# A change to a kernel

A Trainium2 kernel in raw Bass. Each change is traced through the code before it is run; then its result is given, and at the end why.

## The inputs

From the reference program:

~~~python
D_MODEL = 2048
BATCH = 1
SEQ = 256
DEPTH = 1
CHUNK = 64
Q_BLOCK = 128
MLA_HEADS = 16
QK_NOPE = 128
QK_ROPE = 64
V_HEAD = D_MODEL // MLA_HEADS
Q_LORA = 512
KV_LORA = 256
ROPE_THETA = 10000.0
CONV_CH = 1024
CONV_WIDTH = 31
MEM_LEN = 256
MEM_HEADS = 4
MEM_HEAD_DIM = D_MODEL // MEM_HEADS
D_FF = ((-(-8 * D_MODEL // 3)) + 255) // 256 * 256
N_IN = Q_LORA + KV_LORA + QK_ROPE + 2 * CONV_CH + 2 * D_MODEL
EPS = 1e-6
NEG_INF = -1e30
kernel_name = "hybrid_mla_conformer_gated_block"
_drawn_inputs = setup_inputs
def setup_inputs(seed: int = 0) -> dict:
    key = jax.random.key(seed)
    ks = jax.random.split(key, 32)
    f32 = jnp.float32
    L = DEPTH
    def w(k, shape, fan_in):
        return jax.random.normal(k, shape, f32) * (fan_in ** -0.5)
    def gain(k, shape):
        return 1.0 + 0.02 * jax.random.normal(k, shape, f32)
    def bias(k, shape):
        return 0.02 * jax.random.normal(k, shape, f32)
    x = jax.random.normal(ks[0], (BATCH, SEQ, D_MODEL), f32)
    mem = jax.random.normal(ks[1], (BATCH, MEM_LEN, D_MODEL), f32)
    offset = jax.random.randint(ks[2], (BATCH, 1), 0, 4096, dtype=jnp.int32)
    positions = (offset + jnp.arange(SEQ, dtype=jnp.int32)[None, :]).astype(jnp.int32)
    return {
        "x": x,
        "mem": mem,
        "positions": positions,
        "norm_mix": gain(ks[3], (L, D_MODEL)),
        "w_in": w(ks[4], (L, D_MODEL, N_IN), D_MODEL),
        "b_conv_in": bias(ks[5], (L, 2 * CONV_CH)),
        "norm_cq": gain(ks[6], (L, Q_LORA)),
        "w_uq": w(ks[7], (L, Q_LORA, MLA_HEADS * (QK_NOPE + QK_ROPE)), Q_LORA),
        "norm_ckv": gain(ks[8], (L, KV_LORA)),
        "w_ukv": w(ks[9], (L, KV_LORA, MLA_HEADS * (QK_NOPE + V_HEAD)), KV_LORA),
        "w_dw": w(ks[10], (L, CONV_WIDTH, CONV_CH), CONV_WIDTH),
        "b_dw": bias(ks[11], (L, CONV_CH)),
        "ln_conv_g": gain(ks[12], (L, CONV_CH)),
        "ln_conv_b": bias(ks[13], (L, CONV_CH)),
        "w_pw2": w(ks[14], (L, CONV_CH, D_MODEL), CONV_CH),
        "b_pw2": bias(ks[15], (L, D_MODEL)),
        "w_o": w(ks[16], (L, D_MODEL, D_MODEL), D_MODEL),
        "norm_cross": gain(ks[17], (L, D_MODEL)),
        "norm_mem": gain(ks[18], (L, D_MODEL)),
        "w_q_mem": w(ks[19], (L, D_MODEL, D_MODEL), D_MODEL),
        "w_kv_mem": w(ks[20], (L, D_MODEL, 2 * D_MODEL), D_MODEL),
        "w_o_mem": w(ks[21], (L, D_MODEL, D_MODEL), D_MODEL),
        "norm_ffn": gain(ks[22], (L, D_MODEL)),
        "w_gate": w(ks[23], (L, D_MODEL, D_FF), D_MODEL),
        "w_up": w(ks[24], (L, D_MODEL, D_FF), D_MODEL),
        "w_down": w(ks[25], (L, D_FF, D_MODEL), D_FF),
        "norm_final": gain(ks[26], (D_MODEL,)),
    }
def setup_inputs(seed=0):
    import zlib
    import numpy as np
    out = dict(_drawn_inputs(seed))
    spreads = {}
    factors = {'norm_mix': 6.791,
     'b_conv_in': 7.061,
     'norm_cq': 8.0,
     'norm_ckv': 8.0,
     'b_dw': 3.741,
     'ln_conv_g': 6.968,
     'ln_conv_b': 7.746,
     'b_pw2': 4.701,
     'norm_cross': 8.0,
     'norm_mem': 8.0,
     'norm_ffn': 4.021,
     'norm_final': 2.896}
    for name, (base, spread) in spreads.items():
        noise = np.random.default_rng([zlib.crc32(name.encode()), seed]).standard_normal(out[name].shape)
        drawn = base * np.exp(spread * noise) if base else spread * noise
        out[name] = __import__('jax').numpy.asarray(drawn.astype(out[name].dtype))
    for name, factor in factors.items():
        out[name] = (out[name] * factor).astype(out[name].dtype)
    return out
~~~

## The kernel

This version passes the check below. Parts that the changes do not touch are left out, as marked.

~~~python
import math
from contextlib import ExitStack
import numpy as np
import concourse.bass as bass
from concourse import mybir
F32 = mybir.dt.float32
F32R = mybir.dt.float32r
I32 = mybir.dt.int32
ACT = mybir.ActivationFunctionType
ALU = mybir.AluOpType
AX = mybir.AxisListType
ds = bass.ds
P = 128
TOK = 256
NB = TOK // P
D = 2048
DK = D // P
CH = 512
Q_LORA, KV_LORA, ROPE, NOPE, VH = 512, 256, 64, 128, 128
# ... lines 20 to 22 left out
MEM_HEADS = 4
D_FF = 5632
FK = D_FF // P
EPS = 1e-6
MLA_SCALE = float(NOPE + ROPE) ** -0.5
MEM_SCALE = float(D // MEM_HEADS) ** -0.5
NEG = -1e30
HALF = TOK + P
UQ = 2 * (NOPE + ROPE)
# ... lines 32 to 40 stand in the diff
T_A, T_B, T_C = 0, 16, 48
T_E, T_D, T_F = 144, 208, 224
T_G, T_H, T_I, T_J = 256, 288, 320, 496
# ... lines 44 to 51 stand in the diff
VECS = [("norm_mix", 16), ("norm_cross", 16), ("norm_mem", 16), ("norm_ffn", 16),
        ("b_conv_in", 16), ("norm_cq", 4), ("norm_ckv", 2), ("b_dw", 8), ("ln_conv_g", 8), ("ln_conv_b", 8)]
ROW, _n = {}, 0
for _name, _rows in VECS:
    ROW[_name] = _n
    _n += _rows
NVEC = _n
def program(nc, x, memT, positions, vecs, w_in, w_uq, w_ukv, w_dwT, w_pw2, b_pw2, w_o, w_q_mem, w_kv_mem,
# ... lines 60 to 67 left out
    with ctx:
        def sb(stack, name, shape, dt=F32):
            return stack.enter_context(nc.sbuf_tensor(name, shape, dt))
        def sem(name):
            return ctx.enter_context(nc.semaphore(name))
        ident = sb(ctx, "ident", [P, P])
# ... lines 74 to 83 left out
        key_h = row_r
        stage = sb(ctx, "stage", [P, NB, CH])
# ... lines 86 to 94 left out
        ssum = sb(ctx, "ssum", [P, 8, NB])
# ... lines 96 to 100 left out
        negmax = sb(ctx, "negmax", [P, NB, 2])
        rowsum = sb(ctx, "rowsum", [P, NB, 2])
        rowinv = sb(ctx, "rowinv", [P, NB, 2])
# ... lines 104 to 139 left out
        oT = [sb(middle, f"oT{j}", [P, DK, TOK], F32R) for j in range(2)]
        memKT = sb(middle, "memKT", [P, DK, TOK])
        memV = sb(middle, "memV", [P, NB, D])
        probs_m = sb(middle, "probs_m", [P, NB, TOK])
# ... lines 144 to 146 left out
        x_f = [sb(middle, "x_f", [P, 4, TOK])[:, :, :], row_bc[:, 0:4 * TOK].rearrange("p (k t) -> p k t", t=TOK)]
        memqT = [sb(middle, f"memqT{j}", [P, 4, TOK], F32R) for j in range(2)]
        probs_mT = [sb(middle, f"probs_mT{j}", [P, NB, TOK], F32R) for j in range(2)]
        val_h = [sb(middle, f"val_h{j}", [P, NB, CH], F32R) for j in range(2)]
# ... lines 151 to 159 left out
        sc = ctx.enter_context(nc.psum_tensor("sc", [P, 2, CH], F32))
        ov = ctx.enter_context(nc.psum_tensor("ov", [P, CH], F32))
        xt = ctx.enter_context(nc.psum_tensor("xt", [P, CH], F32))
# ... lines 163 to 168 left out
        stage_full = sem("stage_full")
        turned = sem("turned")
# ... lines 171 to 193 left out
        scores_ready, scores_read = sem("scores_ready"), sem("scores_read")
        max_ready, exp_done = sem("max_ready"), sem("exp_done")
        inv_ready = sem("inv_ready")
        probs_turned, probs_out = sem("probs_turned"), sem("probs_out")
        pv_done, gated_step, branch_a = sem("pv_done"), sem("gated_step"), sem("branch_a")
        conv_step = sem("conv_step")
        ln_turned, bn_step, ln_ready, ln_back, silu_ready, convT_hi, convT_lo = (sem(n) for n in
# ... lines 201 to 206 stand in the diff
            ("m_norm", "m_turned", "m_out", "m_pv", "o_hi", "o_done"))
        key_hi, key_lo, val_hi, val_lo, m_out_hi = (sem(n) for n in
            ("key_hi", "key_lo", "val_hi", "val_lo", "m_out_hi"))
        x_new, x_turned, x_gained, x_hi_out, x_lo_out = (sem(n) for n in
            ("x_new", "x_turned", "x_gained", "x_hi_out", "x_lo_out"))
        silu_done, act_turned, act_hi_out, act_lo_out = (sem(n) for n in
            ("silu_done", "act_turned", "act_hi_out", "act_lo_out"))
# ... lines 214 to 217 left out
        def vcol(name, k):
            return vecT[:, ds(k + ROW[name], 1)] if not isinstance(k, int) else \
                vecT[:, ROW[name] + k:ROW[name] + k + 1]
        def cols(start, n):
            return slice(start, start + n) if isinstance(start, int) else ds(start, n)
# ... lines 223 to 230 left out
        def _(sp):
            def tile(base, t, src, kt, n, ahead=0):
# ... lines 233 to 235 left out
                dst = raw[:, s, 0:kt * n].rearrange("p (k n) -> p k n", k=kt)
                sp.dma_start(dst, src).then_inc(raw_full[s], 16)
            def x_piece(lo, hi, done):
                sp.dma_start(xs[:, :, lo:hi], x_v[:, :, lo:hi]).then_inc(done, 16)
# ... lines 240 to 281 left out
            for b in range(NB):
                for c in range(2, 4):
                    at = slice(c * CH, (c + 1) * CH)
# ... lines 285 to 288 left out
        def _(pe):
            mm = nc.tensor.matmul
# ... lines 291 to 317 left out
            def turn_stage(q, fills):
                pe.wait_ge(stage_full, fills)
                for g in range(2):
                    turn_group(q, g, [stage[:, b, (2 * g + k) * P:(2 * g + k + 1) * P]
                                      for k in range(2) for b in range(NB)])
            def operand_ready(q):
                pe.wait_ge(turned_out[0], q + 1)
                pe.wait_ge(turned_out[1], q + 1)
# ... lines 326 to 487 left out
            def tile_products(base, t, pos, n_tiles, lhs, k0, kt, n, chunk):
# ... lines 489 to 491 left out
                for b in range(NB):
                    if first:
                        pe.wait_ge(acc_free[b], chunk)
                    for k in range(kt):
                        hi = lhs[0][:, k0 + k, b * P:(b + 1) * P]
                        lo = lhs[1][:, k0 + k, b * P:(b + 1) * P]
# ... lines 498 to 552 left out
            def pointwise(c, first):
                for t in range(4):
# ... lines 555 to 557 left out
                    if t == 2 and not first:
                        turn_stage(c + (Q_D - 1), 2 * c + 2 * S_D)
            pointwise(0, True)
            with pe.Fori(1, 4) as c:
# ... lines 562 to 565 left out
            def x_operand(t, done, q):
                if t in (0, 2, 4):
                    pe.wait_ge(x_lo_out, done + t // 2 + 1)
                if t == 6:
                    operand_ready(q)
            for t in range(8):
                if t % 2 == 0:
                    operand_ready(Q_D + t // 2)
                products(T_F, t, 8, mixT, 2 * t, 2, CH, C_F)
                if t == 2:
# ... lines 576 to 635 stand in the diff
                x_operand(t, 3, Q_H)
                products(T_I, t, 8, crossT, 2 * t, 2, CH, C_I)
                if t == 1:
                    turn_stage(Q_H, 2 * (S_H + 4))
            for t in range(8):
                products(T_I + 8, t, 8, crossT, 2 * t, 2, CH, C_I + 1)
            with pe.Fori(1, D_FF // CH) as i:
# ... lines 643 to 652 left out
            def last_tiles(base):
                for b in range(NB):
                    for t in range(20, 24):
# ... lines 656 to 659 left out
                        for k in range(kt):
                            hi, lo = (actT[j][:, k0 + k, b * P:(b + 1) * P] for j in range(2))
# ... lines 662 to 676 left out
        def _(act):
            fn = nc.scalar.activation
            def split_hi(base, t, width=TW):
# ... lines 680 to 683 left out
                fn(w_hi[:, s, 0:width], raw[:, s, 0:width], ACT.Copy).then_inc(hi_done, 1)
            def acc_full(b, chunk, last_tile):
                if b == 0:
                    act.wait_ge(acc0_full, chunk + 1)
                else:
                    act.wait_ge(tile_done, last_tile)
            def turned_hi_part(g, count, dst, gain=None, scale=1.0):
                act.wait_ge(turned, count)
                if gain is None:
                    fn(dst[0].rearrange("p k t -> p (k t)"), tp[:, g, :], ACT.Copy, scale=scale)\
                        .then_inc(turned_hi, 1)
                else:
                    for k in range(2):
                        ins = fn(dst[k], tp[:, g, k * TOK:(k + 1) * TOK], ACT.Copy, scale=gain[k])
                    ins.then_inc(turned_hi, 1)
            def sum_squares(n, norm, b, c, src, scale=None):
# ... lines 700 to 702 left out
                fn(junk[:, 0:src.shape[-1]], src, ACT.Square,
                   accum_out=sq[:, norm, b, cols(c, 1)], **kw).then_inc(square_sum, 1)
            tables = [0]
            def load_table(function):
# ... lines 707 to 709 left out
                fn(table_out[:, :], minus_half[:, 0:1], function).then_inc(table_loaded, 1)
# ... lines 711 to 808 left out
            def queries_out(p, q, first):
# ... lines 810 to 812 left out
                fn(qnT[:, :, :].rearrange("p h t -> p (h t)"), tp[:, 0, :], ACT.Copy).then_inc(turned_out[0], 1)
                act.wait_ge(turned, 2 * q + 2)
                fn(qrT[:, :], tp[:, 1, 0:TOK], ACT.Copy).then_inc(turned_out[1], 1)
            def probs_evicted(p, first):
# ... lines 817 to 819 left out
                fn(probsT[:, :, :], sc[:, :, 0:HALF], ACT.Copy).then_inc(probs_out, 1)
            def exponentials(p):
                act.wait_ge(max_ready, 2 * p + 2)
                for h in range(2):
                    for b, (at, keys) in enumerate(((0, P), (P, TOK))):
                        fn(probs[:, h, at:at + keys], probs[:, h, at:at + keys], ACT.Exp,
                           bias=negmax[:, b, h:h + 1], accum_out=rowsum[:, b, h:h + 1]).then_inc(exp_done, 1)
# ... lines 827 to 833 left out
            def operand_hi(g):
                dst, k0 = mem_rows(g)
# ... lines 836 to 838 left out
            def gate_and_pair(i, nth, parity=0, last=False):
                first = nth == 0
                for t in range(12):
# ... lines 842 to 848 left out
                    if t == 9:
                        if not first:
                            act.wait_ge(turned, 2 * i + (2 * Q_C - 1))
                            act.wait_ge(rope_ready, i)
                        for b in range(NB):
                            acc_full(b, i * 3 + (C_C + 1), i * 12 + (T_C + 10))
                            fn(q_tok[:, b, :, :].rearrange("p h d -> p (h d)"), acc[:, b, 0:UQ], ACT.Copy,
                               scale=rfac[:, R_CQ, b:b + 1]).then_inc(q_ready, 1)
                            act.wait_ge(q_ready, 2 * i + (b + 1))
                            act.sem_inc(acc_free[b], 1)
                    if t == 10:
# ... lines 860 to 863 left out
                        for b, dst in enumerate((knT[:, :, :].rearrange("p h t -> p (h t)"),
                                                 v_pair[parity][:, :, :, :].rearrange("p b h d -> p (b h d)"))):
                            acc_full(b, i * 3 + (C_C + 2), i * 12 + (T_C + 12))
                            fn(dst, acc[:, b, :], ACT.Copy).then_inc(kv_ready, 1)
# ... lines 868 to 871 left out
                    if first and t == 2:
                        act.wait_ge(g_ready, 1)
                        sigmoid_turned(1, Q_B)
# ... lines 875 to 879 left out
                    if not first:
                        attention(t, i, nth)
            act.wait_ge(r_ready, R_CKV + 1)
            gate_and_pair(0, 0)
            gate_and_pair(1, 1, 1)
            gate_and_pair(2, 2, 0)
            with act.Fori(1, 3) as j:
# ... lines 887 to 894 stand in the diff
                    act.wait_ge(stage_full, fills + (b + 1))
                    act.sem_inc(acc_free[b], 1)
            def keys_out(c, q):
                for g in range(2):
                    act.wait_ge(turned, 2 * q + (g + 1))
                    fn(memKT[:, cols(c * 4 + 2 * g, 2), :].rearrange("p k t -> p (k t)"), tp[:, g, :], ACT.Copy)\
                        .then_inc(turned_out[g], 1)
            def values_out(c, chunk, last_tile):
                for b in range(NB):
                    acc_full(b, chunk, last_tile)
                    fn(memV[:, b, cols(c * CH, CH)], acc[:, b, :], ACT.Copy, scale=rfac[:, R_MEM, b:b + 1])\
                        .then_inc(acc_free[b], 1)
# ... lines 907 to 913 stand in the diff
                attention(t, PAIRS, PAIRS)
# ... lines 915 to 921 stand in the diff
                    if second and t == 1:
                        probs_evicted(PAIRS - 1, False)
            key_chunk(1, True)
            with act.Fori(2, 4) as c:
                key_chunk(c, False)
            for t in range(8):
                if t == 7:
                    values_out(0, C_E + 4, T_E + 40)
                split_hi(T_E + 32, t + 4)
                if t == 1:
                    keys_out(3, Q_K + 3)
                if t == 3:
                    load_table(ACT.Silu)
                if t == 5:
                    for j in range(CT):
                        if j % 2 == 0:
                            act.wait_ge(ln_back, j // 2 + 1)
                        bank = (sc[:, 0, :], sc[:, 1, :], ov[:, :], xt[:, :])[j // 2]
                        ins = fn(conv[:, j, :], bank[:, (j % 2) * TOK:(j % 2 + 1) * TOK], ACT.Silu,
                                 scale=vcol("ln_conv_g", j), bias=vcol("ln_conv_b", j)).then_inc(silu_ready, 1)
# ... lines 942 to 967 left out
            def x_squares(c, fills, z, norm):
                for b in range(NB):
                    act.wait_ge(stage_full, fills + (b + 1))
                    sum_squares(z + b, norm, b, c, stage[:, b, :])
            def x_part_hi(c, done, gain):
                act.wait_ge(x_turned, done + 1)
                for k in range(4):
                    ins = fn(x_f[done % 2][:, k, :], x_f[done % 2][:, k, :], ACT.Copy, scale=vcol(gain, c * 4 + k))
                ins.then_inc(x_gained, 1)
                act.wait_ge(x_gained, done + 1)
                fn(crossT[0][:, cols(c * 4, 4), :], x_f[done % 2], ACT.Copy).then_inc(x_hi_out, 1)
            def x_update(c, tile0, done, s0, z0, norm, gain):
                for t in range(8):
# ... lines 981 to 983 left out
                    if t == 7:
                        x_squares(c, 2 * c + 2 * s0, 2 * c + z0, norm)
            for t in range(8):
                split_hi(T_F, t + 4)
                if t == 2:
                    merged_hi(3, None, 2 * (Q_D + 3))
                if t == 7:
# ... lines 991 to 1049 stand in the diff
                x_update(c, T_H, 3, S_H, Z_H, R_FFN, "norm_ffn")
            def silu_out(chunk, last_tile, n):
                if not (isinstance(n, int) and n == 0):
                    act.wait_ge(stage_full, 2 * n + 2 * S_I)
                for b in range(NB):
                    acc_full(b, chunk, last_tile)
                    fn(silu_g[:, b, :], acc[:, b, :], ACT.Silu, scale=rfac[:, R_FFN, b:b + 1])\
# ... lines 1057 to 1059 left out
            def act_hi(n):
                act.wait_ge(act_turned, n + 1)
                fn(actT[0][:, cols(n * 4, 4), :], act_f[:, :, :], ACT.Copy).then_inc(act_hi_out, 1)
# ... lines 1063 to 1090 left out
            for b in range(NB):
# ... lines 1092 to 1095 left out
                for c in range(2):
                    at = slice(c * CH, (c + 1) * CH)
                    fn(xs[:, b, at], xs[:, b, at], ACT.Copy, scale=rfac[:, R_FIN, b:b + 1]).then_inc(y_left, 1)
# ... lines 1099 to 1101 left out
        def _(dve):
            V = nc.vector
            def split_lo(base, t, width=TW):
                s = t % RING
                dve.wait_ge(hi_done, base + (t + 1))
                V.tensor_tensor(w_lo[:, s, 0:width], raw[:, s, 0:width], w_hi[:, s, 0:width].bitcast(F32),
                                ALU.subtract).then_inc(lo_done, 1)
            def acc_full(b, chunk, last_tile):
                if b == 0:
                    dve.wait_ge(acc0_full, chunk + 1)
                else:
                    dve.wait_ge(tile_done, last_tile)
            def turned_lo_part(g, count, dst, gain=None, scale=1.0):
                dve.wait_ge(turned_hi, count)
                if gain is None:
                    V.scalar_tensor_tensor(out=dst[1][0].rearrange("p k t -> p (k t)"), in0=tp[:, g, :], scalar=scale,
                                           in1=dst[0][0].rearrange("p k t -> p (k t)").bitcast(F32),
                                           op0=ALU.mult, op1=ALU.subtract).then_inc(turned_out[g], 1)
                else:
                    for k in range(2):
                        ins = V.scalar_tensor_tensor(out=dst[1][k], in0=tp[:, g, k * TOK:(k + 1) * TOK],
                                                     scalar=gain[k], in1=dst[0][k].bitcast(F32),
                                                     op0=ALU.mult, op1=ALU.subtract)
                    ins.then_inc(turned_out[g], 1)
# ... lines 1126 to 1365 left out
            def merge(c, chunk, before):
                for b in range(NB):
                    dve.wait_ge(acc_free[b], chunk + 1)
                    V.scalar_tensor_tensor(out=stage[:, b, :], in0=gates[:, b, cols(c * CH + D, CH)], scalar=1.0,
                                           in1=stage[:, b, :], op0=ALU.add, op1=ALU.mult).then_inc(pw_step, 1)
                for b in range(NB):
                    dve.wait_ge(pw_step, before + (b + 1))
                    V.tensor_tensor(stage[:, b, :], stage[:, b, :], gates[:, b, cols(c * CH, CH)], ALU.add)\
                        .then_inc(stage_full, 1)
# ... lines 1375 to 1400 left out
            def x_turn(t, done, fills):
                if t == 0:
                    dve.wait_ge(stage_full, fills)
                    if done >= 2:
                        dve.wait_ge(x_lo_out, done - 1)
                for n in range((0, 3, 6, 9, 12, 14, 16, 16)[t], (3, 6, 9, 12, 14, 16, 16, 16)[t]):
                    i, j = n // 4, n % 4
                    src = stage[32 * i:32 * i + 32, :, :].rearrange("p b (k c) -> p b k c", c=P)
                    dst = x_f[done % 2][32 * j:32 * j + 32, :, :].rearrange("p k (b t) -> p b k t", b=NB)
# ... lines 1410 to 1412 left out
            def new_x(b, c, chunk, last_tile, fills, free=None, turns=None, copied=None, squared=None):
                if free is not None:
                    dve.wait_ge(turned, free)
                if turns is not None:
                    dve.wait_ge(x_turned, turns)
                if copied is not None:
                    dve.wait_ge(x_new, copied)
                    dve.wait_ge(square_sum, squared)
                acc_full(b, chunk, last_tile)
                V.tensor_tensor(stage[:, b, :], acc[:, b, :], xs[:, b, cols(c * CH, CH)], ALU.add)\
                    .then_inc(stage_full, 1)
                dve.wait_ge(stage_full, fills + (b + 1))
                dve.sem_inc(acc_free[b], 1)
            dve.wait_ge(x_back, 64)
            for t in range(8):
                for b in range(NB) if t == 6 else ():
                    new_x(b, 0, C_F, T_F + 8, 2 * S_F, 2 * (Q_D + 4))
                split_lo(T_F, t + 4)
                if t == 2:
                    merged_lo(3, H_D + 6)
            for c in range(1, 4):
                for t in range(8):
                    for b in range(NB) if t == 6 else ():
                        new_x(b, c, c + C_F, c * 8 + (T_F + 8), 2 * c + 2 * S_F, turns=c,
# ... lines 1437 to 1503 stand in the diff
                        new_x(b, c, c + C_H, c * 8 + (T_H + 8), 2 * c + 2 * S_H, turns=c + 3,
                              copied=c + 4, squared=2 * c + Z_H)
                    split_lo(c * 8 + T_H, t + 4)
                    x_turn(t, c + 2, 2 * c + 2 * S_H)
            def gated_up(b, n, chunk, last_tile):
                if isinstance(n, int) and n == 0:
                    dve.wait_ge(turned, 2 * (Q_H + 1))
                dve.wait_ge(silu_done, 2 * n + (b + 1))
                acc_full(b, chunk, last_tile)
                V.scalar_tensor_tensor(out=stage[:, b, :], in0=acc[:, b, :], scalar=rfac[:, R_FFN, b:b + 1],
                                       in1=silu_g[:, b, :], op0=ALU.mult, op1=ALU.mult).then_inc(stage_full, 1)
                dve.wait_ge(stage_full, 2 * n + (2 * S_I + b + 1))
                dve.sem_inc(acc_free[b], 1)
            def act_turn(t, n):
                if t == 0:
                    dve.wait_ge(stage_full, 2 * n + (2 * S_I + 2))
                if t < 8:
                    for i, j in ((2 * t // 4, 2 * t % 4), ((2 * t + 1) // 4, (2 * t + 1) % 4)):
                        src = stage[32 * i:32 * i + 32, :, :].rearrange("p b (k c) -> p b k c", c=P)
                        dst = act_f[32 * j:32 * j + 32, :, :].rearrange("p k (b t) -> p b k t", b=NB)
# ... lines 1524 to 1526 left out
                if t == 10:
                    dve.wait_ge(act_hi_out, n + 1)
                    V.tensor_tensor(actT[1][:, cols(n * 4, 4), :], act_f[:, :, :],
                                    actT[0][:, cols(n * 4, 4), :].bitcast(F32), ALU.subtract).then_inc(act_lo_out, 1)
# ... lines 1531 to 1564 left out
            for b in range(NB):
# ... lines 1566 to 1569 left out
                V.tensor_reduce(ssum[:, R_FIN, b:b + 1], sq[:, R_FIN, b, :], AX.X, ALU.add).then_inc(sums_step, 1)
# ... lines 1571 to 1739 left out
~~~

## The check

Each version is built for the chip and then run in the instruction-level simulator with its race detector on. The run must end, and the outputs must be finite and agree with the reference within bounds. A version can fail by a data race, a semaphore race, a deadlock, NaN or inf, wrong values, a read of memory that it has not written, or a refusal by the build. The simulator fills memory that was never written with NaN and refuses most reads of bytes that still belong to an earlier tile.

## Change 1, to the kernel above

~~~diff
--- before.py
+++ after.py
@@ -32,9 +32,6 @@
 RING = 4
 TW = 1024
 EARLY_TAPS = 20
-HEAD_PE = {0: (0,), 2: (1,), 5: (3,), 6: (4,)}
-HEAD_ACT = {0: (0,), 2: (1,), 5: (3,), 6: (4,)}
-HEAD_DVE = {0: (0,), 2: (1,), 3: (2,), 5: (3,), 6: (4,)}
 COL_KV = Q_LORA
 COL_U = Q_LORA + KV_LORA + ROPE
 COL_G = COL_U + 2 * CONV_CH
@@ -44,8 +41,8 @@
 T_END = 592
 C_A, C_B, C_C, C_E, C_D, C_F, C_G, C_H, C_I, C_J = 0, 2, 6, 30, 38, 42, 46, 50, 54, 76
 Q_X, Q_CQ, Q_CKV, Q_B, Q_C, Q_LAST = 0, 4, 5, 6, 7, 14
-Q_K, Q_D, Q_F, Q_G, Q_H = 15, 19, 23, 24, 28
-H_X, H_CQ, H_CKV, H_D, H_F, H_G, H_H = 0, 8, 10, 11, 19, 21, 29
+Q_K, Q_D, Q_F, Q_G, Q_H = 15, 19, 23, 24, 26
+H_X, H_CQ, H_CKV, H_D, H_F, H_G, H_H = 0, 8, 10, 11, 19, 21, 25
 S_A, S_B, S_K, S_D, S_F, S_G, S_H, S_I = 0, 2, 6, 10, 14, 18, 22, 26
 Z_X, Z_CQ, Z_CKV, Z_F, Z_H, Z_J = 0, 8, 10, 12, 20, 28
 R_X, R_CQ, R_CKV, R_MEM, R_LN, R_CROSS, R_FFN, R_FIN = range(8)
@@ -201,6 +198,7 @@
             ("ln_turned", "bn_step", "ln_ready", "ln_back", "silu_ready", "convT_hi", "convT_lo"))
         pw_step = sem("pw_step")
         memv_ready = sem("memv_ready")
+        mq_turned, mq_hi, mq_lo = sem("mq_turned"), sem("mq_hi"), sem("mq_lo")
         m_scores, m_max0, m_max, m_exp, m_inv = (sem(n) for n in
             ("m_scores", "m_max0", "m_max", "m_exp", "m_inv"))
         m_norm, m_turned, m_out, m_pv, o_hi, o_done = (sem(n) for n in
@@ -576,60 +574,80 @@
                     turn_stage(Q_D + 3, 2 * (S_D + 4))
             with pe.Fori(1, 4) as c:
                 x_update(c, T_F, C_F, mixT)
-            def mem_attention(t, h, q):
-                if t == 0:
-                    turn_stage(q, 2 * h + 2 * (S_G + 1))
-                if t == 1:
-                    operand_ready(q)
-                    if not (isinstance(h, int) and h == 0):
-                        pe.wait_ge(m_exp, 2 * h)
-                    pe.wait_ge(key_lo, h + 1)
+            def mem_queries(h):
+                turn_stage(Q_G + h - 2, 2 * (S_G + h + 1))
+            def mem_scores(h):
+                if h < 2:
+                    pe.wait_ge(mq_lo, h + 1)
+                else:
+                    operand_ready(Q_G + h - 2)
+                if h > 0:
+                    pe.wait_ge(m_exp, 2 * h)
+                pe.wait_ge(key_lo, h + 1)
+                for b in range(NB):
+                    for k in range(4):
+                        o = sc[:, 0, b * TOK:(b + 1) * TOK]
+                        hi, lo = (memqT[j][:, k, b * P:(b + 1) * P] for j in range(2))
+                        mm(o, lo, key_h[0][:, k, :], start=k == 0, stop=False)
+                        mm(o, hi, key_h[1][:, k, :], start=False, stop=False)
+                        ins = mm(o, hi, key_h[0][:, k, :], start=False, stop=k == 3)
+                ins.then_inc(m_scores, 1)
+            def mem_probs_turn(h):
+                pe.wait_ge(m_norm, 2 * h + 2)
+                if h > 0:
+                    pe.wait_ge(m_out, h)
+                for kb in range(2):
                     for b in range(NB):
-                        for k in range(4):
-                            o = sc[:, 0, b * TOK:(b + 1) * TOK]
-                            hi, lo = (memqT[j][:, k, b * P:(b + 1) * P] for j in range(2))
-                            mm(o, lo, key_h[0][:, k, :], start=k == 0, stop=False)
-                            mm(o, hi, key_h[1][:, k, :], start=False, stop=False)
-                            ins = mm(o, hi, key_h[0][:, k, :], start=False, stop=k == 3)
-                    ins.then_inc(m_scores, 1)
-                if t == 3:
-                    pe.wait_ge(m_norm, 2 * h + 2)
-                    if not (isinstance(h, int) and h == 0):
-                        pe.wait_ge(m_out, h)
-                    for kb in range(2):
-                        for b in range(NB):
-                            ins = turn(sc[:, 1, (2 * kb + b) * P:(2 * kb + b + 1) * P],
-                                       probs_m[:, b, kb * P:(kb + 1) * P], ident[:, :])
-                    ins.then_inc(m_turned, 1)
-                if t == 4:
-                    pe.wait_ge(m_out, h + 1)
-                    if not (isinstance(h, int) and h == 0):
-                        pe.wait_ge(o_done, 2 * h)
-                    pe.wait_ge(val_lo, h + 1)
-                    for g, bank in enumerate((ov, xt)):
-                        for m in range(2):
-                            for kb in range(2):
-                                o = bank[:, m * TOK:(m + 1) * TOK]
-                                at = slice((2 * g + m) * P, (2 * g + m + 1) * P)
-                                mm(o, val_h[1][:, kb, at], probs_mT[0][:, kb, :], start=kb == 0, stop=False)
-                                mm(o, val_h[0][:, kb, at], probs_mT[1][:, kb, :], start=False, stop=False)
-                                ins = mm(o, val_h[0][:, kb, at], probs_mT[0][:, kb, :], start=False, stop=kb == 1)
-                        ins.then_inc(m_pv, 1)
+                        ins = turn(sc[:, 1, (2 * kb + b) * P:(2 * kb + b + 1) * P],
+                                   probs_m[:, b, kb * P:(kb + 1) * P], ident[:, :])
+                ins.then_inc(m_turned, 1)
+            def mem_values(h):
+                pe.wait_ge(m_out, h + 1)
+                if h > 0:
+                    pe.wait_ge(o_done, 2 * h)
+                pe.wait_ge(val_lo, h + 1)
+                for g, bank in enumerate((ov, xt)):
+                    for m in range(2):
+                        for kb in range(2):
+                            o = bank[:, m * TOK:(m + 1) * TOK]
+                            at = slice((2 * g + m) * P, (2 * g + m + 1) * P)
+                            mm(o, val_h[1][:, kb, at], probs_mT[0][:, kb, :], start=kb == 0, stop=False)
+                            mm(o, val_h[0][:, kb, at], probs_mT[1][:, kb, :], start=False, stop=False)
+                            ins = mm(o, val_h[0][:, kb, at], probs_mT[0][:, kb, :], start=False, stop=kb == 1)
+                    ins.then_inc(m_pv, 1)
             for t in range(8):
                 x_operand(t, 0, Q_F)
                 products(T_G, t, 8, crossT, 2 * t, 2, CH, C_G)
                 if t == 1:
                     turn_stage(Q_F, 2 * (S_F + 4))
-            with pe.Fori(1, 4) as c:
+            for c in range(1, 4):
                 for t in range(8):
                     products(c * 8 + T_G, t, 8, crossT, 2 * t, 2, CH, c + C_G)
-                    for step in HEAD_PE.get(t, ()):
-                        mem_attention(step, c - 1, c + (Q_G - 1))
+                    if c == 3 and t == 0:
+                        mem_queries(2)
+                    if c > 1 and t == 1:
+                        mem_scores(c - 2)
+                    if c > 1 and t == 4:
+                        mem_probs_turn(c - 2)
+                        if c == 3:
+                            mem_scores(2)
+                    if c > 1 and t == 5:
+                        mem_values(c - 2)
+                    if c == 3 and t == 7:
+                        mem_probs_turn(2)
             for t in range(8):
                 if t % 2 == 0:
                     pe.wait_ge(o_done, t + 2)
                 products(T_H, t, 8, oT, 2 * t, 2, CH, C_H)
-                mem_attention(t, 3, Q_G + 3)
+                if t == 0:
+                    mem_queries(3)
+                    mem_values(2)
+                if t == 1:
+                    mem_scores(3)
+                if t == 3:
+                    mem_probs_turn(3)
+                if t == 4:
+                    mem_values(3)
             with pe.Fori(1, 4) as c:
                 x_update(c, T_H, C_H, oT)
             for t in range(8):
@@ -887,8 +905,8 @@
                 gate_and_pair(act.snap(j * 2 + 1), 3, 1)
                 gate_and_pair(act.snap(j * 2 + 2), 4, 0)
             gate_and_pair(PAIRS - 1, PAIRS - 1, 1, last=True)
-            def to_stage(chunk, last_tile, fills, before, norm):
-                act.wait_ge(turned, before)
+            def to_stage(chunk, last_tile, fills, read, before, norm):
+                act.wait_ge(read, before)
                 for b in range(NB):
                     acc_full(b, chunk, last_tile)
                     fn(stage[:, b, :], acc[:, b, :], ACT.Copy, scale=rfac[:, norm, b:b + 1]).then_inc(stage_full, 1)
@@ -907,7 +925,7 @@
             for t in range(8):
                 if t == 7:
                     act.wait_ge(r_ready, R_MEM + 1)
-                    to_stage(C_E, T_E + 8, 2 * S_K, 2 * (Q_B + 1), R_MEM)
+                    to_stage(C_E, T_E + 8, 2 * S_K, turned, 2 * (Q_B + 1), R_MEM)
                 split_hi(T_E, t + 4)
                 if t < 5:
                     operand_hi(t + 3)
@@ -915,7 +933,7 @@
             def key_chunk(c, second):
                 for t in range(8):
                     if t == 7:
-                        to_stage(c + C_E, c * 8 + (T_E + 8), 2 * c + 2 * S_K, 2 * c + 2 * Q_K, R_MEM)
+                        to_stage(c + C_E, c * 8 + (T_E + 8), 2 * c + 2 * S_K, turned, 2 * c + 2 * Q_K, R_MEM)
                     split_hi(c * 8 + T_E, t + 4)
                     if t == 1:
                         keys_out(c - 1, c + (Q_K - 1))
@@ -991,59 +1009,95 @@
                     x_squares(0, 2 * S_F, Z_F, R_CROSS)
             for c in range(1, 4):
                 x_update(c, T_F, 0, S_F, Z_F, R_CROSS, "norm_cross")
-            def mem_attention(t, h, q):
-                if t == 0:
+            def mem_queries_hi(h):
+                if h > 0:
+                    act.wait_ge(m_scores, h)
+                if h < 2:
+                    act.wait_ge(mq_turned, h + 1)
+                    fn(memqT[0][:, :, :], x_f[0], ACT.Copy).then_inc(mq_hi, 1)
+                else:
                     for g in range(2):
-                        if g == 0 and not (isinstance(h, int) and h == 0):
-                            act.wait_ge(m_scores, h)
-                        turned_hi_part(g, 2 * q + (g + 1), [memqT[0][:, 2 * g:2 * g + 2, :]])
-                if t == 1:
-                    act.wait_ge(m_max, h + 1)
-                    if not (isinstance(h, int) and h == 0):
-                        act.wait_ge(m_turned, h)
-                        act.wait_ge(m_inv, h)
-                    for b in range(NB):
-                        fn(probs_m[:, b, :], sc[:, 0, b * TOK:(b + 1) * TOK], ACT.Exp, scale=MEM_SCALE,
-                           bias=negmax[:, b, 0:1], accum_out=rowsum[:, b, 0:1]).then_inc(m_exp, 1)
-                if t == 3:
-                    act.wait_ge(m_turned, h + 1)
-                    if not (isinstance(h, int) and h == 0):
-                        act.wait_ge(m_pv, 2 * h)
-                    fn(probs_mT[0][:, :, :].rearrange("p k t -> p (k t)"), sc[:, 1, :], ACT.Copy).then_inc(m_out_hi, 1)
-                if t == 4:
-                    for g, bank in enumerate((ov, xt)):
-                        act.wait_ge(m_pv, 2 * h + (g + 1))
-                        fn(oT[0][:, cols(h * 4 + 2 * g, 2), :].rearrange("p k t -> p (k t)"), bank[:, :], ACT.Copy)\
-                            .then_inc(o_hi, 1)
-            def head_hi(t, h):
-                if t == 5:
-                    if not (isinstance(h, int) and h == 0):
-                        act.wait_ge(m_scores, h)
-                    fn(key_h[0][:, :, :], memKT[:, cols(h * 4, 4), :], ACT.Copy).then_inc(key_hi, 1)
-                if t == 6:
-                    if not (isinstance(h, int) and h == 0):
-                        act.wait_ge(m_pv, 2 * h)
-                    fn(val_h[0][:, :, :], memV[:, :, cols(h * CH, CH)], ACT.Copy).then_inc(val_hi, 1)
+                        turned_hi_part(g, 2 * (Q_G + h - 2) + (g + 1), [memqT[0][:, 2 * g:2 * g + 2, :]])
+            def mem_exp(h):
+                act.wait_ge(m_max, h + 1)
+                if h > 0:
+                    act.wait_ge(m_turned, h)
+                    act.wait_ge(m_inv, h)
+                for b in range(NB):
+                    fn(probs_m[:, b, :], sc[:, 0, b * TOK:(b + 1) * TOK], ACT.Exp, scale=MEM_SCALE,
+                       bias=negmax[:, b, 0:1], accum_out=rowsum[:, b, 0:1]).then_inc(m_exp, 1)
+            def mem_probs_hi(h):
+                act.wait_ge(m_turned, h + 1)
+                if h > 0:
+                    act.wait_ge(m_pv, 2 * h)
+                fn(probs_mT[0][:, :, :].rearrange("p k t -> p (k t)"), sc[:, 1, :], ACT.Copy).then_inc(m_out_hi, 1)
+            def mem_out_hi(h):
+                for g, bank in enumerate((ov, xt)):
+                    act.wait_ge(m_pv, 2 * h + (g + 1))
+                    fn(oT[0][:, h * 4 + 2 * g:h * 4 + 2 * g + 2, :].rearrange("p k t -> p (k t)"), bank[:, :], ACT.Copy)\
+                        .then_inc(o_hi, 1)
+            def keys_hi(h):
+                if h > 0:
+                    act.wait_ge(m_scores, h)
+                fn(key_h[0][:, :, :], memKT[:, h * 4:h * 4 + 4, :], ACT.Copy).then_inc(key_hi, 1)
+            def values_hi(h):
+                if h > 0:
+                    act.wait_ge(m_pv, 2 * h)
+                fn(val_h[0][:, :, :], memV[:, :, h * CH:(h + 1) * CH], ACT.Copy).then_inc(val_hi, 1)
             for t in range(8):
                 if t == 7:
                     act.wait_ge(x_new, 4)
                     act.wait_ge(r_ready, R_CROSS + 1)
-                    to_stage(C_G, T_G + 8, 2 * S_G, 2 * (Q_F + 1), R_CROSS)
+                    to_stage(C_G, T_G + 8, 2 * S_G, turned, 2 * (Q_F + 1), R_CROSS)
                 split_hi(T_G, t + 4)
-                head_hi(t, 0)
+                if t == 5:
+                    keys_hi(0)
+                if t == 6:
+                    values_hi(0)
                 if t == 1:
                     new_x_hi(3, crossT, "norm_cross", 2 * Q_F)
-            with act.Fori(1, 4) as c:
+            for c in range(1, 4):
                 for t in range(8):
                     if t == 7:
-                        to_stage(c + C_G, c * 8 + (T_G + 8), 2 * c + 2 * S_G, 2 * c + 2 * Q_G, R_CROSS)
+                        to_stage(c + C_G, c * 8 + (T_G + 8), 2 * c + 2 * S_G,
+                                 *((mq_turned, c) if c < 3 else (turned, 2 * (Q_G + 1))), R_CROSS)
                     split_hi(c * 8 + T_G, t + 4)
-                    for step in HEAD_ACT.get(t, ()):
-                        mem_attention(step, c - 1, c + (Q_G - 1))
-                    head_hi(t, c)
-            for t in range(8):
+                    if c == 3 and t == 1:
+                        mem_exp(1)
+                        mem_queries_hi(2)
+                    if c == 2 and t == 1:
+                        mem_exp(0)
+                    if c > 1 and t == 2:
+                        keys_hi(c - 1)
+                    if c > 1 and t == 4:
+                        mem_probs_hi(c - 2)
+                        if c == 3:
+                            mem_exp(2)
+                    if c > 1 and t == 5:
+                        mem_out_hi(c - 2)
+                    if c < 3 and t == 6:
+                        mem_queries_hi(c - 1)
+                    if c == 3 and t == 6:
+                        keys_hi(3)
+                    if c == 2 and t == 7:
+                        values_hi(1)
+                    if c == 3 and t == 5:
+                        values_hi(2)
+            for t in range(8):
+                if t == 0:
+                    mem_probs_hi(2)
                 split_hi(T_H, t + 4)
-                mem_attention(t, 3, Q_G + 3)
+                if t == 0:
+                    mem_queries_hi(3)
+                    mem_out_hi(2)
+                if t == 1:
+                    mem_exp(3)
+                if t == 2:
+                    values_hi(3)
+                if t == 3:
+                    mem_probs_hi(3)
+                if t == 4:
+                    mem_out_hi(3)
                 if t == 7:
                     x_squares(0, 2 * S_H, Z_H, R_FFN)
             for c in range(1, 4):
@@ -1437,67 +1491,118 @@
                               copied=c, squared=2 * c + Z_F)
                     split_lo(c * 8 + T_F, t + 4)
                     x_turn(t, c - 1, 2 * c + 2 * S_F)
-            def mem_attention(t, h, q):
+            def mem_query_turns(t, h):
                 if t == 0:
+                    dve.wait_ge(stage_full, 2 * (S_G + h + 1))
+                    dve.wait_ge(x_lo_out, 3)
+                    if h > 0:
+                        dve.wait_ge(mq_lo, h)
+                for n in range((0, 3, 6, 9, 12, 14, 16, 16)[t], (3, 6, 9, 12, 14, 16, 16, 16)[t]):
+                    i, j = n // 4, n % 4
+                    src = stage[32 * i:32 * i + 32, :, :].rearrange("p b (k c) -> p b k c", c=P)
+                    dst = x_f[0][32 * j:32 * j + 32, :, :].rearrange("p k (b t) -> p b k t", b=NB)
+                    ins = V.transpose(dst[:, :, :, 32 * i:32 * i + 32], src[:, :, :, 32 * j:32 * j + 32])
+                if t == 5:
+                    ins.then_inc(mq_turned, 1)
+            def mem_queries_lo(h):
+                if h < 2:
+                    dve.wait_ge(mq_hi, h + 1)
+                    V.tensor_tensor(memqT[1][:, :, :], x_f[0], memqT[0][:, :, :].bitcast(F32), ALU.subtract)\
+                        .then_inc(mq_lo, 1)
+                else:
+                    dve.wait_ge(m_scores, h)
                     for g in range(2):
-                        if g == 0 and not (isinstance(h, int) and h == 0):
-                            dve.wait_ge(m_scores, h)
-                        turned_lo_part(g, 2 * h + (H_G + g + 1), [[memqT[j][:, 2 * g:2 * g + 2, :]] for j in range(2)])
-                if t == 1:
-                    dve.wait_ge(m_scores, h + 1)
-                    if not (isinstance(h, int) and h == 0):
-                        dve.wait_ge(m_exp, 2 * h)
-                    V.tensor_reduce(ssum[:, R_LN, :], sc[:, 0, :].rearrange("p (b k) -> p b k", b=NB), AX.X,
-                                    ALU.max, negate=True).then_inc(m_max0, 1)
-                    dve.wait_ge(m_max0, h + 1)
-                    V.tensor_scalar(negmax[:, :, 0], ssum[:, R_LN, :], MEM_SCALE, None, ALU.mult).then_inc(m_max, 1)
-                if t == 2:
-                    dve.wait_ge(m_exp, 2 * h + 2)
-                    V.reciprocal(rowinv[:, :, 0], rowsum[:, :, 0]).then_inc(m_inv, 1)
-                    dve.wait_ge(m_inv, h + 1)
-                    for b in range(NB):
-                        V.tensor_scalar(probs_m[:, b, :], probs_m[:, b, :], rowinv[:, b, 0:1], None, ALU.mult)\
-                            .then_inc(m_norm, 1)
-                if t == 3:
-                    dve.wait_ge(m_out_hi, h + 1)
-                    hi, lo = (probs_mT[j][:, :, :].rearrange("p k t -> p (k t)") for j in range(2))
-                    V.tensor_tensor(lo, sc[:, 1, :], hi.bitcast(F32), ALU.subtract).then_inc(m_out, 1)
-                if t == 4:
-                    for g, bank in enumerate((ov, xt)):
-                        dve.wait_ge(o_hi, 2 * h + (g + 1))
-                        hi, lo = (oT[j][:, cols(h * 4 + 2 * g, 2), :].rearrange("p k t -> p (k t)") for j in range(2))
-                        V.tensor_tensor(lo, bank[:, :], hi.bitcast(F32), ALU.subtract).then_inc(o_done, 1)
-            def head_lo(t, h):
-                if t == 5:
-                    dve.wait_ge(key_hi, h + 1)
-                    V.tensor_tensor(key_h[1][:, :, :], memKT[:, cols(h * 4, 4), :], key_h[0][:, :, :].bitcast(F32),
-                                    ALU.subtract).then_inc(key_lo, 1)
-                if t == 6:
-                    dve.wait_ge(val_hi, h + 1)
-                    V.tensor_tensor(val_h[1][:, :, :], memV[:, :, cols(h * CH, CH)], val_h[0][:, :, :].bitcast(F32),
-                                    ALU.subtract).then_inc(val_lo, 1)
+                        turned_lo_part(g, 2 * (h - 2) + (H_G + g + 1), [[memqT[j][:, 2 * g:2 * g + 2, :]] for j in range(2)])
+            def mem_max(h):
+                dve.wait_ge(m_scores, h + 1)
+                if h > 0:
+                    dve.wait_ge(m_exp, 2 * h)
+                V.tensor_reduce(ssum[:, R_LN, :], sc[:, 0, :].rearrange("p (b k) -> p b k", b=NB), AX.X,
+                                ALU.max, negate=True).then_inc(m_max0, 1)
+                dve.wait_ge(m_max0, h + 1)
+                V.tensor_scalar(negmax[:, :, 0], ssum[:, R_LN, :], MEM_SCALE, None, ALU.mult).then_inc(m_max, 1)
+            def mem_norm(h):
+                dve.wait_ge(m_exp, 2 * h + 2)
+                V.reciprocal(rowinv[:, :, 0], rowsum[:, :, 0]).then_inc(m_inv, 1)
+                dve.wait_ge(m_inv, h + 1)
+                for b in range(NB):
+                    V.tensor_scalar(probs_m[:, b, :], probs_m[:, b, :], rowinv[:, b, 0:1], None, ALU.mult)\
+                        .then_inc(m_norm, 1)
+            def mem_probs_lo(h):
+                dve.wait_ge(m_out_hi, h + 1)
+                hi, lo = (probs_mT[j][:, :, :].rearrange("p k t -> p (k t)") for j in range(2))
+                V.tensor_tensor(lo, sc[:, 1, :], hi.bitcast(F32), ALU.subtract).then_inc(m_out, 1)
+            def mem_out_lo(h):
+                for g, bank in enumerate((ov, xt)):
+                    dve.wait_ge(o_hi, 2 * h + (g + 1))
+                    hi, lo = (oT[j][:, h * 4 + 2 * g:h * 4 + 2 * g + 2, :].rearrange("p k t -> p (k t)") for j in range(2))
+                    V.tensor_tensor(lo, bank[:, :], hi.bitcast(F32), ALU.subtract).then_inc(o_done, 1)
+            def keys_lo(h):
+                dve.wait_ge(key_hi, h + 1)
+                V.tensor_tensor(key_h[1][:, :, :], memKT[:, h * 4:h * 4 + 4, :], key_h[0][:, :, :].bitcast(F32),
+                                ALU.subtract).then_inc(key_lo, 1)
+            def values_lo(h):
+                dve.wait_ge(val_hi, h + 1)
+                V.tensor_tensor(val_h[1][:, :, :], memV[:, :, h * CH:(h + 1) * CH], val_h[0][:, :, :].bitcast(F32),
+                                ALU.subtract).then_inc(val_lo, 1)
             for t in range(8):
                 if t == 0:
                     mean_square(R_CROSS, D, 4, Z_F + 8)
                 split_lo(T_G, t + 4)
-                head_lo(t, 0)
+                if t == 5:
+                    keys_lo(0)
+                if t == 6:
+                    values_lo(0)
                 if t == 1:
                     new_x_lo(3, "norm_cross", H_F)
-            with dve.Fori(1, 4) as c:
+            for c in range(1, 4):
                 for t in range(8):
                     split_lo(c * 8 + T_G, t + 4)
-                    for step in HEAD_DVE.get(t, ()):
-                        mem_attention(step, c - 1, c + (Q_G - 1))
-                    head_lo(t, c)
+                    if c == 3 and t == 1:
+                        mem_max(1)
+                        mem_queries_lo(2)
+                    if c == 2 and t == 1:
+                        mem_max(0)
+                    if c > 1 and t == 2:
+                        keys_lo(c - 1)
+                    if c > 1 and t == 3:
+                        mem_norm(c - 2)
+                    if c > 1 and t == 4:
+                        mem_probs_lo(c - 2)
+                        if c == 3:
+                            mem_max(2)
+                    if c < 3:
+                        mem_query_turns(t, c - 1)
+                    if c > 1 and t == 5:
+                        mem_out_lo(c - 2)
+                        if c == 3:
+                            mem_norm(2)
+                            values_lo(2)
+                    if c < 3 and t == 6:
+                        mem_queries_lo(c - 1)
+                    if c == 3 and t == 6:
+                        keys_lo(3)
+                    if c == 2 and t == 7:
+                        values_lo(1)
             dve.wait_ge(x_new, 4)
             for t in range(8):
                 for b in range(NB) if t == 6 else ():
-                    new_x(b, 0, C_H, T_H + 8, 2 * S_H, 2 * (Q_G + 4))
-                if t in (0, 2):
-                    mem_attention(t, 3, Q_G + 3)
+                    new_x(b, 0, C_H, T_H + 8, 2 * S_H, 2 * (Q_G + 2))
+                if t == 0:
+                    mem_probs_lo(2)
+                    mem_queries_lo(3)
                 split_lo(T_H, t + 4)
-                if t not in (0, 2):
-                    mem_attention(t, 3, Q_G + 3)
+                if t == 0:
+                    mem_out_lo(2)
+                if t == 1:
+                    mem_max(3)
+                if t == 2:
+                    mem_norm(3)
+                    values_lo(3)
+                if t == 3:
+                    mem_probs_lo(3)
+                if t == 4:
+                    mem_out_lo(3)
             for c in range(1, 4):
                 for t in range(8):
                     for b in range(NB) if t == 6 else ():
~~~

### Trace

**Step 1. Hunks in order.**
- The `HEAD_*` tables go.
- `Q_H` goes 28→26 and `H_H` 29→25.
- Semaphores `mq_turned`, `mq_hi`, `mq_lo` are added.
- PE: `mem_attention` is split into `mem_queries/scores/probs_turn/values` (banks `sc` 0 and 1, `ov`, `xt`, `tp`). The `Fori` over G becomes a Python loop.
- ACT: `to_stage` gains `read`, with three call sites altered. The attention parts touch `memqT[0]`, `probs_m`, `probs_mT[0]`, `key_h[0]`, `val_h[0]`, `oT[0]`.
- DVE: `mem_query_turns` writes `x_f[0]` from `stage`. The lo halves and softmax steps are re-placed, and `new_x` waits on `2 * (Q_G + 2)`.

**Step 2. Counts.** Heads 0 and 1 no longer go through `tp`; heads 2 and 3 use q = 24 and 25, so the next q is 26 = `Q_H`. Each q adds two `turned_hi`: 21 becomes 25 = `H_H`. `2 * (h - 2) + (H_G + g + 1)` gives 22, 23 for head 2 and 24, 25 for head 3. ACT's `2 * (Q_G + h - 2) + (g + 1)` gives 49, 50 and 51, 52. `2 * (Q_G + 2)` = 52 is the end of head 3's turn. The stage fill for head h is 2*(18+h+1): 38, 40, 42, 44, matching `2 * c + 2 * S_G` plus two. All agree.

**Step 3. Is `stage` overwritten early?**
- `to_stage` for c=1 waits `mq_turned` ≥ 1, and for c=2 waits ≥ 2. The increment is on the last transpose at t == 5, `range(14, 16)`, so `ins` exists there. The transposes share DVE's strict FIFO.
- For c=3 the wait is `turned` ≥ 50, PE's read of head 2.
- In H, `new_x` waits 52.

Every overwrite has its reader's count.

**Step 4. `x_f[0]`: who holds it?** Its F use ends with done=2, and `dve.wait_ge(x_lo_out, 3)` stands before the first new transpose. PE needs the same count at t=4 of G chunk 0, through `x_operand(t, 0, Q_F)`, so it is reachable. Head 1's turn waits `mq_lo` ≥ 1. That increment comes after DVE's `mq_hi` wait, so ACT's read has ended too. In H the next writer is `x_turn` with done=4. By then DVE has passed `m_scores` ≥ 2, whose PE instruction waited `mq_lo` ≥ 2. The buffer is free.

The new turn uses the same block formula as `x_turn`: 16 blocks, tokens 32i to columns, feature 32j to partitions, k the 128-column block. PE reads `memqT[j][:, k, b * P:...]`, and `memqT` is also [P, 4, TOK]. The layout fits. `transpose` has one input; `tensor_tensor` has two SBUF inputs starting at partition 0, so the quadrant hang the Trainium skill warns of does not arise.

**Step 5. Can the engines deadlock?** Let n = 8c + t. The body of the split's slot wait is left out. Taking the cautious reading, ACT's split in iteration n needs PE tile n, DVE's split follows ACT's, and PE tile n needs the split of iteration n-4.
- n=8..13: DVE turns head 0; stage 38 came at n=7. n=14: ACT `mq_hi` 1, DVE `mq_lo` 1.
- n=17: PE scores(0) needs `mq_lo` 1 and `key_lo` 1 (n=5). DVE max, ACT exp follow. n=18: `keys_hi(1)` waits `m_scores` 1. n=19: norm. n=20: turn, hi, lo. n=21: values needs `m_out` 1 and `val_lo` 1 (n=6).
- n=22: `mem_queries_hi(1)` waits `m_scores` 1 and `mq_turned` 2 (n=21). n=23: `to_stage` 2, then `values_hi(1)` with `m_pv` 2.

Nothing waits on a later PE tile.

**Step 6. The dense chunk, c=3.**
- n=24: PE turns head 2; stage 42 came at n=23.
- n=25: scores(1) needs `mq_lo` 2, `m_exp` 2, `key_lo` 2. ACT runs exp(1), then query hi(2), which needs `m_scores` 2 and `turned` 49. DVE runs max(1), then query lo(2). ACT's exp waits on DVE's max, which precedes query lo, so no crossing occurs.
- n=26: keys(2). n=27: norm(1).
- n=28: PE turns probs(1), then scores(2) with `turned_out` 25, `m_exp` 4, `key_lo` 3. ACT: probs hi(1), exp(2). DVE: probs lo(1), max(2). Both orders match.
- n=29: values(1) needs `m_out` 2, `o_done` 2, `val_lo` 2. ACT: out hi(1), values hi(2). DVE: out lo(1), norm(2), values lo(2).
- n=30: keys(3) after `m_scores` 3. n=31: PE turns probs(2) with `m_norm` 6 and `m_out` 2.

The chunk drains.

**Step 7. The join into H, t=0.** Could DVE's pre-split `mem_queries_lo(3)` block the ring? It waits `turned_hi` 24, which ACT gives after its split of n=32, after PE's tile 32. PE's tile needs DVE iteration 28 and `o_done` 2. PE then turns head 3 (stage 44, filled by ACT at n=31) and waits `m_out` 3, which DVE issues first, in `mem_probs_lo(2)`. That depends on ACT's `mem_probs_hi(2)`, placed before ACT's split and needing `m_turned` 3 and `m_pv` 4. The chain is acyclic.

Afterwards: n=33 scores(3) needs `key_lo` 4 and `turned_out` 26; n=34 needs `o_done` 4 from n=29, and norm/values(3); n=35 probs; n=36 needs `o_done` 6 from n=32; n=38 needs `o_done` 8 from n=36. All precede their consumers.

**Step 8. PSUM banks.** The Trainium skill makes two engines on one bank at once an error, reads included.
- Bank `sc` 0: PE writes(h) after `m_exp` 2h; DVE reads, then ACT after `m_max`.
- Bank `sc` 1: PE after `m_out` h; ACT, then DVE after `m_out_hi`.
- `ov`/`xt`: PE after `o_done` 2h; ACT, then DVE after `o_hi`.

Head 2's scores in bank 0 while head 1's probabilities sit in bank 1 are distinct banks. The `tp` reuse guard in `turn_group` is left out; its q sequence stays consecutive.

**Step 9. Shared buffers under overlap.** `probs_m`: exp(2) waits `m_turned` 2, after PE read head 1. `rowsum`: exp waits `m_inv` h. `negmax`: max waits `m_exp` 2h. `val_h` hi waits `m_pv` 2h, and lo follows `val_hi`. `probs_mT` hi waits `m_pv` 2h. `memqT`: hi(2) and lo(2) both wait `m_scores` 2; lo(1) has no direct wait, but `mq_hi` 2 follows ACT's `m_scores` 1. Each is closed.

**Step 10. Build matters.** Each new semaphore has a single incrementing engine. `*((mq_turned, c) if ...)` fills `read, before`, and the printed E and key callers pass `turned`. Callers in left-out lines cannot be checked. Python integers suit the helpers, which already take them for chunk 0. No SBUF is added.

**Step 11. Weighing.** No fault was found. The riskiest new access is DVE's reuse of `x_f[0]`, closed by `dve.wait_ge(x_lo_out, 3)` and `dve.wait_ge(mq_lo, h)`; the overlap at n=28 comes second, closed by the `m_exp` and `m_turned` waits. The forecast is that the version will pass, with the remaining doubt in the unprinted lines.

Verdict before the run: it passes the check (chance of passing: 87 in 100).

### Result

The version passed the check. It also gave the right result on a Trainium2 chip.

## Why change 1 passed

A near version failed with a data race:

~~~text
RaceCondition: Single-core race (core 0)
WRITE(x_f) without proper synchronization with prior op READ(x_f) which is DVE instruction #828, but this WRITE is only synchronized with DVE instructions through #826.
Prior Instruction I-10692 : DVE TensorTensor wait:S[mq_hi]>=1 out=[dt.float32r@memqT1_set:[[1024, 128], [1, 1024]]] in=[dt.float32@x_f_set:[[1024, 128], [1, 1024]], dt.float32@memqT0_set:[[1024, 128], [1, 1024]]] op=AluOpType.subtract  update:S[mq_lo]++1
Current Instruction I-10699 : DVE StreamTranspose wait:S[x_lo_out]>=3 out=[dt.float32@x_f_set:[[1024, 32], [128, 2], [256, 4], [1, 32]]] in=[dt.float32@stage_set:[[1024, 32], [128, 8], [1, 32]]] 
~~~

From that version to this one:

~~~diff
--- before.py
+++ after.py
@@ -1496,4 +1496,6 @@
                     dve.wait_ge(stage_full, 2 * (S_G + h + 1))
                     dve.wait_ge(x_lo_out, 3)
+                    if h > 0:
+                        dve.wait_ge(mq_lo, h)
                 for n in range((0, 3, 6, 9, 12, 14, 16, 16)[t], (3, 6, 9, 12, 14, 16, 16, 16)[t]):
                     i, j = n // 4, n % 4
~~~

The tightest reuse is `x_f[0]`. Heads 0 and 1 both turn through it: `mem_queries_lo(0)` reads it as `in0` of a subtract, then `mem_query_turns(0, 1)` transposes the next head's queries into it. Both run on DVE.

The line that orders them is `dve.wait_ge(mq_lo, h)` under `if h > 0`. With h = 1 it waits for the one increment from head 0's subtract. The subtract itself waits on `mq_hi`, so ACT's copy out of `x_f[0]` has ended too.

The near version lacks those two lines. Its message names I-10692, the subtract with `wait:S[mq_hi]>=1` and `update:S[mq_lo]++1`, against I-10699, a transpose with `wait:S[x_lo_out]>=3`: head 0's read and head 1's write.

`x_lo_out` concerns an earlier use. The `stage_full` wait of 40 reaches furthest into DVE through ACT's `mq_turned` wait, so it likely covers DVE up to head 0's last transpose, likely #826; the read is #828.

The rule behind the message: in the checker a DVE write after a DVE read of the same bytes needs a wait or an explicit drain. The Trainium skill describes DVE as strict FIFO and measures stale data for read-after-write, not this order. Harm of the near version on a chip: not run.

The trace in hindsight. The forecast was right. Step 4 decided it: it names head 1's wait on `mq_lo` ≥ 1 and shows that ACT's read is covered as well. It spells out ACT's read rather than DVE's own subtract, the pair in the near message, but the cited wait closes both.

Recounted: turns 24 and 25, lo counts 22 to 25, stage fills 38, 40, 42, 44, `new_x` at 52, and `o_done` 4, 6, 8 in the H chunk all hold. One count is false: Step 1 says three `to_stage` call sites are altered, but the diff alters four, two for E and the keys and two for G. No later step rests on that count.

Step 5 rested on an assumed slot wait in the left-out split body. Step 8 left the `tp` guard and Step 10 left unprinted callers unseen; the pass settles these for the simulator, and the reported chip run gave right values.

To carry over. When a staging buffer is reused for successive heads, check that a wait (direct or through another engine) or an explicit drain ahead of each new write covers the last reader's completion, even when reader and writer share the DVE queue; a wait that covers only the previous writes does not satisfy the race detector.
